# A change to a kernel

A Trainium2 kernel in Tile for eight cores. Each change is traced through the code before it is run; then its result is given, and at the end why.

## The inputs

From the reference program:

~~~python
D_MODEL = 2048
BATCH = 1
SEQ = 256
DEPTH = 1
HEAD_DIM = 128
A_HEADS = 12
DILATED_PATTERNS = ((128, 1), (512, 4), (2048, 16))
B_HEADS = 8
M_HEADS = 4
M_HEAD_DIM = 256
MEM_LEN = 256
A_WIDTH = A_HEADS * HEAD_DIM
B_WIDTH = B_HEADS * HEAD_DIM
M_WIDTH = M_HEADS * M_HEAD_DIM
N_BRANCH = 3
BLK = 128
REL_BUCKETS = 32
REL_MAX_DIST = 2048
EPS = 1e-6
IN_WIDTHS = (A_WIDTH, A_WIDTH, A_WIDTH, A_WIDTH,
             B_WIDTH, B_WIDTH, B_WIDTH, B_WIDTH, B_HEADS,
             M_WIDTH, M_WIDTH, N_BRANCH * D_MODEL)
IN_COLS = 4 * A_WIDTH + 4 * B_WIDTH + B_HEADS + 2 * M_WIDTH + N_BRANCH * D_MODEL
kernel_name = "hybrid_gated_dilated_fox_memory_block"
_drawn_inputs = setup_float32
def setup_float32(seed: int = 0) -> dict:
    key = jax.random.key(0)
    ks = jax.random.split(key, 20)
    f32 = jnp.float32
    def gain(k, shape):
        return 1.0 + 0.02 * jax.random.normal(k, shape, f32)
    return {
        "x": jax.random.normal(ks[0], (BATCH, SEQ, D_MODEL), f32),
        "mem": jax.random.normal(ks[1], (BATCH, MEM_LEN, D_MODEL), f32),
        "norm_g": gain(ks[2], (DEPTH, D_MODEL)),
        "mem_norm_g": gain(ks[3], (DEPTH, D_MODEL)),
        "w_in": jax.random.normal(ks[4], (DEPTH, D_MODEL, IN_COLS), f32) * D_MODEL ** -0.5,
        "b_forget": jnp.linspace(2.0, 6.0, B_HEADS, dtype=f32)[None]
                    + 0.1 * jax.random.normal(ks[5], (DEPTH, B_HEADS), f32),
        "b_gate": 0.02 * jax.random.normal(ks[6], (DEPTH, N_BRANCH, D_MODEL), f32),
        "rel_bias": 0.1 * jax.random.normal(ks[7], (REL_BUCKETS, A_HEADS), f32),
        "q_norm_a": gain(ks[8], (DEPTH, HEAD_DIM)),
        "k_norm_a": gain(ks[9], (DEPTH, HEAD_DIM)),
        "q_norm_b": gain(ks[10], (DEPTH, HEAD_DIM)),
        "k_norm_b": gain(ks[11], (DEPTH, HEAD_DIM)),
        "q_norm_m": gain(ks[12], (DEPTH, M_HEAD_DIM)),
        "k_norm_m": gain(ks[13], (DEPTH, M_HEAD_DIM)),
        "w_mem_kv": jax.random.normal(ks[14], (DEPTH, D_MODEL, 2 * M_WIDTH), f32) * D_MODEL ** -0.5,
        "w_proj_a": jax.random.normal(ks[15], (DEPTH, A_WIDTH, D_MODEL), f32) * A_WIDTH ** -0.5,
        "w_proj_b": jax.random.normal(ks[16], (DEPTH, B_WIDTH, D_MODEL), f32) * B_WIDTH ** -0.5,
        "w_proj_m": jax.random.normal(ks[17], (DEPTH, M_WIDTH, D_MODEL), f32) * M_WIDTH ** -0.5,
        "w_out": jax.random.normal(ks[18], (DEPTH, D_MODEL, D_MODEL), f32) * D_MODEL ** -0.5,
    }
def setup_float32(seed=0):
    import zlib
    import numpy as np
    out = dict(_drawn_inputs(seed))
    spreads = {}
    factors = {'norm_g': 8.0,
     'mem_norm_g': 8.0,
     'b_gate': 8.0,
     'rel_bias': 8.0,
     'q_norm_a': 8.0,
     'k_norm_a': 8.0,
     'q_norm_b': 8.0,
     'k_norm_b': 8.0,
     'q_norm_m': 8.0,
     'k_norm_m': 8.0}
    for name, (base, spread) in spreads.items():
        noise = np.random.default_rng([zlib.crc32(name.encode()), seed]).standard_normal(out[name].shape)
        drawn = base * np.exp(spread * noise) if base else spread * noise
        out[name] = __import__('jax').numpy.asarray(drawn.astype(out[name].dtype))
    for name, factor in factors.items():
        out[name] = (out[name] * factor).astype(out[name].dtype)
    return out
def setup_inputs():
    return {k: jnp.asarray(v).astype(jnp.bfloat16) for k, v in setup_float32(0).items()}
~~~

## The kernel

This version passes the check below. Parts that the changes do not touch are left out, as marked.

~~~python
import math
import numpy as np
import ml_dtypes
from concourse import bass, mybir
from concourse.masks import make_identity
from concourse.replica_groups import get_cc_xor_peer_info
BF = mybir.dt.bfloat16
HF = mybir.dt.float16
F32 = mybir.dt.float32
ALU = mybir.AluOpType
ACTF = mybir.ActivationFunctionType
AX = mybir.AxisListType
GROUPS = [list(range(8))]
NEG = -1.0e30
MASK = -60000.0
EPS = 1e-6
KT = 16
def input_shard_spec():
    return {}
def _bias_basis():
    d = 255 - np.arange(512)
    dc = np.maximum(d, 1).astype(np.float32)
    large = 16 + (np.log(dc / np.float32(16)) / np.float32(math.log(128)) * 16).astype(np.int32)
    bucket = np.where(d < 16, np.maximum(d, 0), np.minimum(large, 31))
    m = ((d >= 0) & (d <= 128)).astype(int) + ((d >= 0) & (d % 4 == 0)) + ((d >= 0) & (d % 16 == 0))
    out = np.zeros((34, 512), np.float32)
    for y in range(512):
        if m[y] > 0:
            out[bucket[y], y] = 1.0
    ln = np.where(m > 0, np.log(np.maximum(m, 1)), NEG).astype(np.float32)
    hi = ln.astype(ml_dtypes.bfloat16).astype(np.float32)
    out[32] = hi
    out[33] = np.where(m > 0, ln - hi, 0.0)
    return out.astype(ml_dtypes.bfloat16)
def kernel(tc, ins, outs):
    nc = tc.nc
# ... lines 37 to 39 left out
    p = pid // 2
    x, mem = ins["x"][0], ins["mem"][0]
    w_in, w_kv = ins["w_in"][0], ins["w_mem_kv"][0]
    def inline(name, arr):
        return nc.inline_tensor(arr.view(np.uint8), name=name).bitcast(BF)
    oh_d = inline("c_oh", _bias_basis())
    scr_f = nc.dram_tensor("scr_f", [3, 384], HF)
    scr_r = nc.dram_tensor("scr_r", [256], F32)
    from contextlib import ExitStack
    PE, ACT, DVE, POOL, SP = (
        mybir.EngineType.PE,
        mybir.EngineType.Activation,
        mybir.EngineType.DVE,
        mybir.EngineType.Pool,
        mybir.EngineType.SP,
    )
    with ExitStack() as es:
        pool = es.enter_context(tc.sbuf_pool(name="sbuf", bufs=1))
        acc = es.enter_context(tc.psum_pool(name="acc", bufs=4))
        tpp = es.enter_context(tc.psum_pool(name="tpp", bufs=2))
        att = es.enter_context(tc.psum_pool(name="att", bufs=2))
        es.enter_context(tc.manual_schedule(engines={PE, ACT, DVE, POOL, SP}))
        gp = nc.gpsimd
        def new_acc():
            return acc.tile([128, 512], F32, name="acc", tag="acc")
        def new_acc_h():
            return acc.tile([128, 1024], HF, name="acch", tag="acc")
        def new_att_h():
            return att.tile([128, 1024], BF, name="atth", tag="att")
        def new_tp(dt):
            return tpp.tile([128, 512 if dt == F32 else 1024], dt, name="tp", tag="tp")
        def new_att():
            return att.tile([128, 512], F32, name="att", tag="att")
        wv = w_in.rearrange("(kt p) c -> p kt c", p=128)
        kvv = w_kv.rearrange("(kt p) c -> p kt c", p=128)
        xv = x.rearrange("(t p) c -> p t c", p=128)
        xs = pool.tile([128, 2, 2048], BF, name="xs")
        ms = pool.tile([32, 2048], BF, name="ms")
        msn = pool.tile([32, 2048], HF, name="msn")
        tri = pool.tile([128, 5, 128], BF, name="tri")
        flip = pool.tile([128, 128], BF, name="flip")
        xres = pool.tile([128, 2, 256], BF, name="xres")
        RING = 14
        PACE = 4
        FREE = 12
        SLOT = 2304
        flight = []
        st = dict(next=0, issued=0, used=0)
        def paced(inst):
            if len(flight) >= FREE + PACE:
                tc.add_manual_dep(
# ... lines 91 to 95 left out
            if st.get("after"):
                tc.add_manual_dep(
                    inst.ins,
                    st["after"].ins.name,
                    mybir.DependencyInfo(mybir.DependencyClass.Sync, mybir.DependencyReason.DATA),
                    reason="the broadcast goes first",
                )
            flight.append(inst)
        chunks = []
        loaded = {}
        def ring(nk, n, parts, late=0):
            chunks.append((nk, n, parts, late))
        def plain(f):
            chunks.append(f)
        def load_x(c, eng=nc.sync):
            paced(eng.dma_start(out=xs[:, :, c * 512 : (c + 1) * 512], in_=xv[:, :, c * 512 : (c + 1) * 512]))
# ... lines 112 to 129 left out
        AK = ((0, 6), (6, 11), (11, 16))
# ... lines 131 to 135 left out
        GORD = (1, 0, 2)
        for b in GORD:
            for h in range(2):
# ... lines 139 to 142 left out
                )
        def wcols(name, k0, k1):
            return lambda: ins[name][0].rearrange("(kt p) c -> p kt c", p=128)[:, k0:k1, bass.ds(pid * 256, 256)]
        ring(8, 256, [(0, 256, wcols("w_proj_b", 0, 8))])
# ... lines 147 to 160 left out
        held = []
        def want():
            st["used"] += 1
            prefetch()
            return loaded[st["used"] - 1]
        def prefetch():
            while st["next"] < len(chunks) and (st["issued"] < max(st["used"], 1) - 1 + RING or callable(chunks[st["next"]])):
                ch = chunks[st["next"]]
                st["next"] += 1
                if callable(ch):
                    ch()
                    continue
                nk, n, parts, late = ch
                tile = pool.tile([128, SLOT], BF, name="W", tag="W", bufs=RING)
                v = tile[:, 0 : nk * n].rearrange("p (k n) -> p k n", k=nk)
                cuts = (0, nk) if len(parts) > 1 else (0, nk // 2, nk)
                for i, (o, w, f) in enumerate(parts):
                    def load(o=o, w=w, f=f, v=v, cuts=cuts):
                        for k0, k1 in zip(cuts, cuts[1:]):
                            paced(nc.sync.dma_start(out=v[:, k0:k1, o : o + w], in_=f()[:, k0:k1, :]))
                    if i < len(parts) - late:
                        load()
                    else:
                        held.append(load)
                loaded[st["issued"]] = v
                st["issued"] += 1
        ident = pool.tile([128, 128], BF, name="ident")
        make_identity(nc, ident[:])
        sm = pool.tile([46, 128], BF, name="sm")
# ... lines 190 to 192 left out
        tab = pool.tile([34, 12], BF, name="tab")
        gp.memset(tab[:], 1.0)
        gp.dma_start(out=tab[0:32, :], in_=ins["rel_bias"][:, :])
        oh = pool.tile([34, 384], BF, name="oh")
        gp.dma_start(out=oh[:], in_=oh_d[:, bass.ds(128 - r * 128, 384)])
        bfb = pool.tile([128, 8], BF, name="bfb")
        gp.dma_start(out=bfb[:], in_=ins["b_forget"][0].partition_broadcast(128))
        gp.dma_start(out=sm[32:33, :], in_=ins["q_norm_a"][:, :])
        gp.dma_start(out=sm[33:34, :], in_=ins["k_norm_a"][:, :])
        gp.dma_start(out=sm[34:35, :], in_=ins["q_norm_b"][:, :])
        gp.dma_start(out=sm[35:36, :], in_=ins["k_norm_b"][:, :])
        gp.dma_start(out=sm[36:38, :], in_=ins["q_norm_m"][0].rearrange("(a b) -> a b", b=128))
        gp.dma_start(out=sm[38:40, :], in_=ins["k_norm_m"][0].rearrange("(a b) -> a b", b=128))
        gp.dma_start(out=sm[16:32, :], in_=ins["mem_norm_g"][0].rearrange("(a b) -> a b", b=128))
        for b in range(3):
            gp.dma_start(
                out=sm[40 + 2 * b : 42 + 2 * b, :],
                in_=ins["b_gate"][0, b, bass.ds(pid * 256, 256)].rearrange("(j c) -> j c", c=128),
            )
        eF = pool.tile([128, 2, 2, 8, 128], BF, name="eF")
        gp.memset(eF[:, :, :, 1:, :], 0.0)
        for blk, val in ((0, 1.0), (1, 1.0), (2, 0.0), (3, 0.0), (4, NEG)):
            gp.memset(tri[:, blk, :], val)
        for blk, sign, val in ((0, -1, 0.0), (3, 1, NEG)):
            gp.affine_select(
                out=tri[:, blk, :],
                in_=tri[:, blk, :],
                compare_op=ALU.is_ge,
                fill=val,
                base=0,
                pattern=[[-sign, 128]],
                channel_multiplier=sign,
            )
        gp.memset(flip[:], 0.0)
        gp.affine_select(
            out=flip[:],
            in_=flip[:],
            compare_op=ALU.not_equal,
            fill=1.0,
            base=-127,
            pattern=[[1, 128]],
            channel_multiplier=1,
        )
        SC = 32.0
        eps_x = pool.tile([128, 1], F32, name="eps_x")
        nc.vector.memset(eps_x[:], EPS / SC / SC)
        eps_h = pool.tile([128, 1], F32, name="eps_h")
        nc.vector.memset(eps_h[:], EPS)
        warm = pool.tile([128, 512], BF, name="warm")
        nc.vector.memset(warm[:], 0.0)
        def rsqrt(name, ss, n, mul, eps):
            y = pool.tile([128, n], F32, name=f"rq_{name}")
            nc.scalar.activation(y[:], ss, ACTF.Ln, scale=mul, bias=eps[:])
            nc.scalar.activation(y[:], y[:], ACTF.Exp, scale=-0.5)
            return y
        wps = new_att()
        for _ in range(4):
            nc.tensor.matmul(wps[:], warm[:, 0:128], warm[:], start=True, stop=True)
        cols = pool.tile([128, 46], F32, name="cols")
        identh = pool.tile([128, 128], HF, name="identh")
        nc.vector.tensor_copy(identh[:], ident[:])
        junk = pool.tile([128, 2048], BF, name="junk")
        xT = pool.tile([128, KT, 256], HF, name="xT")
        mT = pool.tile([128, 256, KT], HF, name="mT")
        mT1 = pool.tile([128, 32, KT], HF, name="mT1")
        def transposed(k0, n):
            ps = new_tp(BF)
            if k0 == 0:
                small = new_att_h()
                nc.tensor.transpose(small[:, 0:16], sm[0:16, :], ident[0:16, 0:16])
                nc.vector.tensor_scalar(cols[:, 0:16], small[:, 0:16], 1.0 / SC, None, ALU.mult)
            v = ps[:].rearrange("p (k t) -> p k t", k=4)
            for kk in range(n):
                for t in range(2):
                    nc.tensor.transpose(
                        v[:, kk, t * 128 : t * 128 + 128],
                        xs[:, t, (k0 + kk) * 128 : (k0 + kk) * 128 + 128],
                        ident[:],
                    )
            w = 1 if k0 == 0 else 2
            for kk in range(0, n, w):
                k = k0 + kk
                g = cols[:, k : k + w].unsqueeze(2).to_broadcast([128, w, 256])
                nc.vector.tensor_tensor(xT[:, k : k + w, :], v[:, kk : kk + w], g, ALU.mult)
        G = {
            "a": pool.tile([128, 7, 384], HF, name="G_a"),
            "b": pool.tile([128, 7, 256], HF, name="G_b"),
            "m": pool.tile([128, 7, 256], HF, name="G_m"),
        }
        slotF = [0, 6]
        slotS = [1, 2]
        def evac(eng, dst, src, rs):
            if eng == "v":
                nc.vector.tensor_scalar(dst, src, rs, None, ALU.mult)
            else:
                nc.scalar.activation(dst, src, ACTF.Copy, scale=rs)
        def slot(nm, s):
            return G[nm][:, s, :]
        def exchange(nm):
            g = G[nm]
            with tc.collective(
                replica_groups=GROUPS, shared_outs=[g[:, 3:6, :]], sems=1, alternate_barrier_sems=True
            ) as cc:
                (recv,) = cc.sems
                for arm in tc.SwitchCoreId([mybir.EngineType.Pool], n=128):
                    peer = get_cc_xor_peer_info(arm.logical, 1, node_id_4=arm.node_id_4)
                    rr = arm.logical % 2
                    m = peer.peer_dma_mask
                    kw = dict(remote_sem=recv, pid=peer.peer_pid, routing_id=peer.peer_routing_id, dma_engine_mask=m)
                    cc.remote_dma(g[:, 3, :], g[:, 6 - 6 * rr, :], **kw)
                    cc.remote_dma(g[:, 4:6, :], g[:, 1:3, :], **kw)
                    cc.wait_inc(recv, 2 * m.bit_count(), acquire=[g[:, 3:6, :]])
        def broadcast(dst, src):
            with tc.collective(replica_groups=GROUPS, shared_outs=[dst], sems=1) as cc:
                inc = cc.remote_dma_broadcast_einops(dst, src, remote_sem=cc.sems[0], repeat="R p f -> S p R f")
                cc.wait_inc(cc.sems[0], inc, acquire=[dst])
        frow = pool.tile([3, 384], HF, name="frow")
        T_A = pool.tile([128, 3, 256], HF, name="T_A")
        def bias_a():
            psf = new_att()
            tabm = pool.tile([34, 3], BF, name="tabm")
            nc.vector.tensor_copy(tabm[:], tab[:, bass.ds(p * 3, 3)])
            nc.tensor.matmul(psf[0:3, 0:384], tabm[:], oh[:], start=True, stop=True)
            nc.vector.tensor_scalar(frow[:], psf[0:3, 0:384], MASK, None, ALU.max)
        aB = [new_acc() for _ in range(2)]
        ssx = pool.tile([128, 2, 4], F32, name="ssx")
        def x_chunk(c):
            if c == 0:
                transposed(0, 2)
                transposed(2, 2)
            else:
                transposed(4 * c, 4)
            for t in range(2):
                nc.scalar.activation(
                    junk[:, 0:512], xs[:, t, c * 512 : c * 512 + 512], ACTF.Square, accum_out=ssx[:, t, c : c + 1]
                )
        def b_cols(W, c, n0, n1):
            for kk in range(4):
                for t in range(2):
                    nc.tensor.matmul(
                        aB[t][:, n0:n1],
                        xT[:, c * 4 + kk, t * 128 : t * 128 + 128],
                        W[:, kk, n0:n1],
                        start=c == 0 and kk == 0 and n0 == 0,
                        stop=c == 3 and kk == 3,
                    )
        ssm = pool.tile([32, 1], F32, name="ssm")
        rsm = pool.tile([32, 1], F32, name="rsm")
        def mem_stats():
            nc.scalar.activation(junk[0:32, :], ms[:], ACTF.Square, accum_out=ssm[:])
            nc.scalar.activation(rsm[:], ssm[:], ACTF.Ln, scale=1.0 / 2048, bias=eps_h[0:32, :])
            nc.scalar.activation(rsm[:], rsm[:], ACTF.Exp, scale=-0.5)
        def mem_transpose():
            ps = new_tp(HF)
            for kt in range(KT):
                nc.tensor.transpose(
                    ps[:, kt * 32 : kt * 32 + 32], msn[:, kt * 128 : kt * 128 + 128], identh[0:32, 0:32]
                )
            nc.vector.tensor_tensor(
                mT1[:].rearrange("p t k -> p k t"),
                ps[:, 0:512].rearrange("p (k t) -> p k t", k=KT),
                cols[:, 16:32].unsqueeze(2).to_broadcast([128, KT, 32]),
                ALU.mult,
            )
        prefetch()
        x_chunk(0)
        W = want()
        b_cols(W, 0, 0, 256)
        x_chunk(1)
        b_cols(W, 0, 256, 512)
        x_chunk(2)
        W = want()
        b_cols(W, 1, 0, 256)
        b_cols(W, 1, 256, 512)
        x_chunk(3)
        W = want()
        b_cols(W, 2, 0, 256)
        b_cols(W, 2, 256, 512)
        ssx2 = pool.tile([128, 2], F32, name="ssx2")
        nc.vector.tensor_reduce(ssx2[:], ssx[:], AX.X, ALU.add)
        rs_x = rsqrt("x", ssx2[:], 2, 1.0 / 2048 / SC / SC, eps_x)
        mem_stats()
        bias_a()
        b_cols(want(), 3, 0, 512)
        for t in range(2):
            evac("v", slot("b", slotF[t]), aB[t][:, 0:256], rs_x[:, t : t + 1])
            evac("s", slot("b", slotS[t]), aB[t][:, 256:512], rs_x[:, t : t + 1])
        nc.vector.tensor_scalar(msn[:], ms[:], rsm[:], None, ALU.mult)
        exchange("b")
        gp.dma_start(out=scr_f[:, :], in_=frow[:])
        gp.dma_start(out=scr_r[:].rearrange("(t p) -> p t", p=128), in_=rs_x[:])
        def small_vectors():
            pst = new_tp(BF)
            nc.tensor.transpose(pst[:, 0:46], sm[:, :], ident[0:46, 0:46])
            nc.vector.tensor_scalar(cols[:, 16:32], pst[:, 16:32], 1.0 / SC, None, ALU.mult)
            nc.vector.tensor_copy(cols[:, 32:46], pst[:, 32:46])
            for i, (a, b, s) in enumerate(((32, 33, 128), (34, 35, 128), (36, 38, 256), (37, 39, 256))):
                nc.vector.scalar_tensor_tensor(
                    gqk[:, i : i + 1], cols[:, a : a + 1], 1.0 / math.sqrt(s), cols[:, b : b + 1], ALU.mult, ALU.mult
                )
            nc.vector.tensor_scalar(bgh[:], cols[:, 40:46], 0.5, None, ALU.mult)
        gqk = pool.tile([128, 4], F32, name="gqk")
        bgh = pool.tile([128, 6], F32, name="bgh")
        rbc = pool.tile([128, 256], F32, name="rbc")
        lfe = pool.tile([128, 8, 16], HF, name="lfe")
        T_B = pool.tile([128, 2, 256], F32, name="T_B")
        def bias_b():
            lfm = pool.tile([128, 2, 2], HF, name="lfm")
            lfe0 = lfe[:, 0, :].rearrange("p (t h) -> p t h", t=2)
            nc.vector.tensor_copy(lfm[:], lfe0[:, :, bass.ds(p * 2, 2)])
            mk = tri[:].rearrange("p b c -> p (b c)")[:, bass.ds(384 - r * 128, 256)]
            psc = new_att()
            for i in range(2):
                for t in range(2):
                    nc.tensor.matmul(
                        psc[:, i * 256 + t * 128 : i * 256 + 256],
                        lfm[:, t, i : i + 1].to_broadcast([128, 128]),
                        tri[:, 0 : 2 - t, :],
                        start=t == 0,
                        stop=t == 1,
                    )
            nc.vector.tensor_tensor(
                T_B[:],
                mk.unsqueeze(1).to_broadcast([128, 2, 256]),
                psc[:].rearrange("p (h k) -> p h k", h=2),
                ALU.subtract,
            )
        everyO = {
            "a": pool.tile([128, 8, 3, 128], BF, name="eO_a"),
            "b": pool.tile([128, 8, 2, 128], BF, name="eO_b"),
            "m": pool.tile([128, 8, 2, 128], BF, name="eO_m"),
        }
        sent = {}
        coll = {}
        def send(dst, src, i):
            return coll["cc"].remote_dma_broadcast_einops(
                dst, src, remote_sem=coll["cc"].sems[i], repeat="R p f -> S p R f"
            )
        def attention(nm):
# ... lines 432 to 437 left out
            sq = pool.tile([128, 3 * n], HF, name="sq", tag="sq")
# ... lines 439 to 441 left out
            ss = pool.tile([128, 3 * nh], F32, name=f"ssh_{nm}")
# ... lines 443 to 450 left out
            V = pool.tile([128, 2, n], HF, name=f"V_{nm}")
# ... lines 452 to 455 left out
            kn = pool.tile([128, 3, n], HF, name=f"kn_{nm}")
# ... lines 457 to 462 left out
            qT = pool.tile([128, nch, 128], HF, name=f"qT_{nm}")
            kT = pool.tile([128, nch, 256], HF, name=f"kT_{nm}")
# ... lines 465 to 486 left out
            th = pool.tile([128, n], F32, name="th", tag="th", bufs=2)
# ... lines 488 to 492 left out
            P = pool.tile([128, nh * 256], HF, name=f"P_{nm}")
            den = pool.tile([128, nh], F32, name=f"den_{nm}")
            mx = pool.tile([128, nh], F32, name=f"mx_{nm}")
            srcs = []
            for h0 in range(0, nh, 2):
                hs = list(range(h0, min(h0 + 2, nh)))
                m = len(hs)
                S = new_att()
# ... lines 501 to 515 left out
                if nm == "b":
                    src = pool.tile([128, 512], F32, name="sb")
# ... lines 518 to 536 left out
            PT = pool.tile([128, nh * 256], HF, name=f"PT_{nm}")
# ... lines 538 to 542 left out
            rd = pool.tile([128, nh], F32, name=f"rd_{nm}")
            nc.vector.reciprocal(rd[:], den[:])
            sz = pool.tile([128, n], F32, name=f"sz_{nm}")
            nc.vector.tensor_tensor(sz[:], th[:], gz, ALU.mult)
            yield
            O = new_att()
            for h in range(nh):
                for t in range(2):
                    nc.tensor.matmul(
                        O[:, h * dh : h * dh + dh],
                        PT[:, h * 256 + t * 128 : h * 256 + t * 128 + 128],
                        V[:, t, h * dh : h * dh + dh],
                        start=t == 0,
                        stop=t == 1,
                    )
            og = pool.tile([128, n], BF, name=f"og_{nm}")
            for h in range(nh):
                sl = slice(h * dh, h * dh + dh)
                nc.vector.scalar_tensor_tensor(og[:, sl], O[:, sl], rd[:, h : h + 1], sz[:, sl], ALU.mult, ALU.mult)
            yield
            ps = new_tp(BF)
            for c in range(nch):
                nc.tensor.transpose(ps[:, c * 128 : c * 128 + 128], og[:, c * 128 : c * 128 + 128], ident[:])
            oT = pool.tile([128, n], BF, name=f"oT_{nm}")
            done = nc.vector.tensor_copy(oT[:], ps[:, 0:n])
            if nm == "m":
                st["after"] = done
                for load in held:
                    load()
            dst = everyO[nm][:].rearrange("p r c q -> p r (c q)")
            if nm == "b":
                broadcast(dst, oT[:])
            else:
                sent[nm] = send(dst, oT[:], "am".index(nm))
            yield
        def proj_a(s):
            aA = [new_acc() for _ in range(2)]
            for k0, k1 in AK:
                W = want()
                for kt in range(k0, k1):
                    for t in range(2):
                        nc.tensor.matmul(
                            aA[t][:, 0:384],
                            xT[:, kt, t * 128 : t * 128 + 128],
                            W[:, kt - k0, :],
                            start=kt == 0,
                            stop=kt == KT - 1,
                        )
                    if kt % 2 and kt != KT - 1:
                        yield
            for t in range(2):
                evac("vs"[t], slot("a", (slotF, slotS)[s][t]), aA[t][:, 0:384], rs_x[:, t : t + 1])
            yield
        def proj_kv():
            aK = [new_acc() for _ in range(2)]
            for h in range(2):
                W = want()
                for kk in range(8):
                    kt = h * 8 + kk
                    for t in range(2):
                        nc.tensor.matmul(
                            aK[t][:, 0:256],
                            mT[:, t * 128 : t * 128 + 128, kt],
                            W[:, kk, :],
                            start=kt == 0,
                            stop=kt == KT - 1,
                        )
                    if kk == 3:
                        yield
                if h == 0:
                    yield
            for t in range(2):
                evac("s", slot("m", slotS[t]), aK[t][:, 0:256], SC)
            exchange("m")
            yield
        gth = pool.tile([128, 3, 2, 256], BF, name="gth")
        gss = {}
        def gates():
            for b in GORD:
                pg = new_acc()
                for h in range(2):
                    W = want()
# ... lines 625 to 637 left out
                gs = pool.tile([128, 2, 256], F32, name=f"gs{b}")
                gss[b] = gs
                nc.vector.tensor_tensor(
                    gs[:],
                    pg[:].rearrange("p (j t) -> p j t", j=2),
                    rbc[:].unsqueeze(1).to_broadcast([128, 2, 256]),
                    ALU.mult,
                )
                yield
        def gate_tanh(b):
            for jj in range(2):
                nc.scalar.activation(
                    gth[:, b, jj, :], gss[b][:, jj, :], ACTF.Tanh, scale=0.5, bias=bgh[:, 2 * b + jj : 2 * b + jj + 1]
                )
        aM = [new_acc() for _ in range(2)]
        for h in range(2):
            W = want()
            for kk in range(8):
                kt = h * 8 + kk
                for t in range(2):
                    nc.tensor.matmul(
                        aM[t][:, 0:264],
                        xT[:, kt, t * 128 : t * 128 + 128],
                        W[:, kk, :],
                        start=kt == 0,
                        stop=kt == KT - 1,
                    )
            if h == 0:
                small_vectors()
                mem_transpose()
        at = {nm: attention(nm) for nm in "bam"}
        next(at["b"])
        next(at["b"])
        ff = pool.tile([128, 2, 8], F32, name="ff")
        for t in range(2):
            nc.vector.scalar_tensor_tensor(
                ff[:, t, :], aM[t][:, 0:8], rs_x[:, t : t + 1], bfb[:], ALU.mult, ALU.add
            )
        fa = pool.tile([128, 2, 8], F32, name="fa")
        nc.vector.scalar_tensor_tensor(fa[:], ff[:], -1.0, ff[:], ALU.mult, ALU.max)
        next(at["b"])
        nc.scalar.activation(fa[:], fa[:], ACTF.Exp, scale=-1.0)
        nc.scalar.activation(fa[:], fa[:], ACTF.Ln, bias=1.0)
        for t in range(2):
            evac("s", slot("m", slotF[t]), aM[t][:, 8:264], rs_x[:, t : t + 1])
        lfb = pool.tile([128, 2, 8], HF, name="lfb")
        nc.vector.scalar_tensor_tensor(lfb[:], ff[:], 0.0, fa[:], ALU.min, ALU.subtract)
        dmT = mT[:].rearrange("p (r t) k -> p r (t k)", r=8)
        with tc.collective(replica_groups=GROUPS, shared_outs=[lfe[:], dmT], sems=2) as cc:
            inc = [
                cc.remote_dma_broadcast_einops(d, v, remote_sem=cc.sems[i], repeat="R p f -> S p R f")
                for i, (d, v) in enumerate(
                    ((lfe[:], lfb[:].rearrange("p t h -> p (t h)")), (dmT, mT1[:].rearrange("p t k -> p (t k)")))
                )
            ]
            for i, d in enumerate((lfe[:], dmT)):
                cc.wait_inc(cc.sems[i], inc[i], acquire=[d])
        gp.dma_start(out=rbc[:], in_=scr_r[:].partition_broadcast(128))
        gp.dma_start(out=T_A[:], in_=bass.AP(scr_f, 0, [[1, 128], [384, 3], [1, 256]]))
        def step(g):
            next(g, None)
        for u in range(2):
            gp.tensor_copy(xres[:, :, u * 128 : u * 128 + 128], xs[:, :, bass.ds(pid * 128 + u * 1024, 128)])
        fa0, fa1 = proj_a(0), proj_a(1)
        kv = proj_kv()
        gt = gates()
        def play(score):
            for o in score.split():
                if o in "bam":
                    step(at[o])
                elif o[0] == "t":
                    gate_tanh(int(o[1]))
                else:
                    {"0": lambda: step(fa0), "1": lambda: step(fa1), "k": lambda: step(kv), "g": lambda: step(gt),
                     "B": bias_b, "X": lambda: exchange("a")}[o]()
        play("0 0 b b 0 0 0 B b b 0 0 0 1 b 1 b 1 b 1 1 1 1 1 X")
        play("k k a k k a g a g g g m a a g m a m a g g m a m g m a m g")
        with tc.collective(
            replica_groups=GROUPS, shared_outs=[everyO["a"][:], everyO["m"][:]], sems=2
        ) as coll["cc"]:
            play("m a g m g m g")
            for i, nm in enumerate("am"):
                coll["cc"].wait_inc(coll["cc"].sems[i], sent[nm], acquire=[everyO[nm][:]])
        W_p = {"b": [want()], "a": [want(), want()], "m": [want()]}
        W_o = [want(), want()]
        eM0 = pool.tile([128, 8, 256], BF, name="eM0")
        eM1 = [pool.tile([128, 8, 128], BF, name=f"eM1{jj}") for jj in range(2)]
        mgT = pool.tile([128, 2, 2, 128], BF, name="mgT")
        def project(nm, t, jj, pu, o):
            nch = 3 if nm == "a" else 2
            for k in range(4 * nch):
                w = W_p[nm][k // 6] if nm == "a" else W_p[nm][0]
                nc.tensor.matmul(
                    pu[:, o : o + 128],
                    w[:, k % 6 if nm == "a" else k, jj * 128 : jj * 128 + 128],
                    everyO[nm][:, 2 * (k // nch) + t, k % nch, :],
                    start=k == 0,
                    stop=k == 4 * nch - 1,
                )
        part = pool.tile([128, 2, 2, 128], F32, name="part")
        def gated(nm, t, j0, j1, pu):
            d = pool.tile([128, j1 - j0, 128], F32, name=f"mp_{nm}{t}{j0}")
            nc.vector.scalar_tensor_tensor(
                d[:],
                gth[:, "abm".index(nm), j0:j1, t * 128 : t * 128 + 128],
                1.0,
                pu[:, 0 : (j1 - j0) * 128].rearrange("p (j q) -> p j q", q=128),
                ALU.add,
                ALU.mult,
            )
            return d
        def branch_b(t):
            pu = new_acc()
            for jj in range(2):
                project("b", t, jj, pu, jj * 128)
            nc.vector.scalar_tensor_tensor(
                part[:, :, t],
                gth[:, 1, :, t * 128 : t * 128 + 128],
                1.0,
                pu[:, 0:256].rearrange("p (j q) -> p j q", j=2),
                ALU.add,
                ALU.mult,
            )
        def branch_a(t):
            pu = new_acc()
            for jj in range(2):
                project("a", t, jj, pu, jj * 128)
            d = gated("a", t, 0, 2, pu)
            nc.vector.tensor_tensor(part[:, :, t], part[:, :, t], d[:], ALU.add)
        def branch_m(t, j0, j1):
            pu = new_acc() if t == 0 else new_tp(F32)
            for jj in range(j0, j1):
                project("m", t, jj, pu, (jj - j0) * 128)
            d = gated("m", t, j0, j1, pu)
            nc.vector.tensor_tensor(mgT[:, t, j0:j1], part[:, j0:j1, t], d[:], ALU.add)
# ... lines 773 to 777 left out
        PIECES = ((0, 0), (0, 1), (1, 0), (1, 1))
        fin = pool.tile([128, 2, 256], BF, name="fin")
# ... lines 780 to 843 left out
~~~

## The check

Each version is built for the chip and then run in the instruction-level simulator with its race detector on. The run must end, and the outputs must be finite and agree with the reference within bounds. A version can fail by a data race, a semaphore race, a deadlock, NaN or inf, wrong values, a read of memory that it has not written, or a refusal by the build. The simulator fills memory that was never written with NaN and refuses most reads of bytes that still belong to an earlier tile. Tile gives a tile its slot at its first write; tiles of one tag take their slots in the order in which the code first writes them, while other ready work may be reordered; a deadlock over slots is found when the kernel is built. The race detector takes semaphore waits and drains, with what follows from them, as order. Queue order serves between TensorE's matmuls and transposes, except in the row-tile case below; on another engine it does not order a compute instruction's write after an earlier compute instruction's read, whatever the distance. It also counts as data races, when nothing orders them, two engines on one PSUM bank and 32-partition quadrant, reads included; two matmuls from different row tiles of one tiling mode into one bank and quadrant; and two Pool instructions in which different Q7 cores both read or both write the same 16 partitions, the cores being counted from each operand's start partition. A wait on an engine's compute instruction covers its earlier compute instructions. Most reads of SBUF or PSUM bytes last written under another tensor's name are refused, padding included.

## Change 1, to the kernel above

~~~diff
--- before.py
+++ after.py
@@ -43,8 +43,8 @@
     def inline(name, arr):
         return nc.inline_tensor(arr.view(np.uint8), name=name).bitcast(BF)
     oh_d = inline("c_oh", _bias_basis())
+    scr_t = nc.dram_tensor("scr_t", [128, 768], HF)
     scr_f = nc.dram_tensor("scr_f", [3, 384], HF)
-    scr_r = nc.dram_tensor("scr_r", [256], F32)
     from contextlib import ExitStack
     PE, ACT, DVE, POOL, SP = (
         mybir.EngineType.PE,
@@ -77,7 +77,6 @@
         ms = pool.tile([32, 2048], BF, name="ms")
         msn = pool.tile([32, 2048], HF, name="msn")
         tri = pool.tile([128, 5, 128], BF, name="tri")
-        flip = pool.tile([128, 128], BF, name="flip")
         xres = pool.tile([128, 2, 256], BF, name="xres")
         RING = 14
         PACE = 4
@@ -223,16 +222,6 @@
                 pattern=[[-sign, 128]],
                 channel_multiplier=sign,
             )
-        gp.memset(flip[:], 0.0)
-        gp.affine_select(
-            out=flip[:],
-            in_=flip[:],
-            compare_op=ALU.not_equal,
-            fill=1.0,
-            base=-127,
-            pattern=[[1, 128]],
-            channel_multiplier=1,
-        )
         SC = 32.0
         eps_x = pool.tile([128, 1], F32, name="eps_x")
         nc.vector.memset(eps_x[:], EPS / SC / SC)
@@ -251,6 +240,8 @@
         cols = pool.tile([128, 46], F32, name="cols")
         identh = pool.tile([128, 128], HF, name="identh")
         nc.vector.tensor_copy(identh[:], ident[:])
+        ones = pool.tile([128, 1], HF, name="ones")
+        nc.vector.memset(ones[:], 1.0)
         junk = pool.tile([128, 2048], BF, name="junk")
         xT = pool.tile([128, KT, 256], HF, name="xT")
         mT = pool.tile([128, 256, KT], HF, name="mT")
@@ -314,7 +305,7 @@
             nc.vector.tensor_copy(tabm[:], tab[:, bass.ds(p * 3, 3)])
             nc.tensor.matmul(psf[0:3, 0:384], tabm[:], oh[:], start=True, stop=True)
             nc.vector.tensor_scalar(frow[:], psf[0:3, 0:384], MASK, None, ALU.max)
-        aB = [new_acc() for _ in range(2)]
+        aBF, aBS = new_acc(), new_acc()
         ssx = pool.tile([128, 2, 4], F32, name="ssx")
         def x_chunk(c):
             if c == 0:
@@ -326,16 +317,49 @@
                 nc.scalar.activation(
                     junk[:, 0:512], xs[:, t, c * 512 : c * 512 + 512], ACTF.Square, accum_out=ssx[:, t, c : c + 1]
                 )
-        def b_cols(W, c, n0, n1):
+        def b_first(W, c):
+            for kk in range(4):
+                for jj in range(2):
+                    nc.tensor.matmul(
+                        aBF[:, jj * 256 : jj * 256 + 256],
+                        W[:, kk, jj * 128 : jj * 128 + 128],
+                        xT[:, c * 4 + kk, :],
+                        start=c == 0 and kk == 0 and jj == 0,
+                        stop=c == 3 and kk == 3 and jj == 1,
+                    )
+        def b_second(W, c):
             for kk in range(4):
                 for t in range(2):
                     nc.tensor.matmul(
-                        aB[t][:, n0:n1],
+                        aBS[:, t * 256 : t * 256 + 256],
                         xT[:, c * 4 + kk, t * 128 : t * 128 + 128],
-                        W[:, kk, n0:n1],
-                        start=c == 0 and kk == 0 and n0 == 0,
-                        stop=c == 3 and kk == 3,
-                    )
+                        W[:, kk, 256:512],
+                        start=c == 0 and kk == 0 and t == 0,
+                        stop=c == 3 and kk == 3 and t == 1,
+                    )
+        rbc = pool.tile([128, 256], F32, name="rbc")
+        def rows_of_rs():
+            rs16 = pool.tile([128, 2], HF, name="rs16")
+            nc.vector.tensor_copy(rs16[:], rs_x[:])
+            ps = new_att()
+            for t in range(2):
+                nc.tensor.matmul(
+                    ps[:, t * 128 : t * 128 + 128],
+                    rs16[:, t : t + 1].to_broadcast([128, 128]),
+                    identh[:],
+                    start=t == 0,
+                    stop=t == 1,
+                )
+            nc.vector.tensor_copy(rbc[:], ps[:, 0:256])
+        def evac_T(nm, t, c0, src):
+            m = src.shape[1]
+            tk = slice(t * 128, t * 128 + 128)
+            nc.vector.tensor_tensor(
+                G[nm][:, slotF[t], c0 * 128 : (c0 + m) * 128].rearrange("p (c q) -> p c q", q=128),
+                src[:, :, tk],
+                rbc[:, tk].unsqueeze(1).to_broadcast([128, m, 128]),
+                ALU.mult,
+            )
         ssm = pool.tile([32, 1], F32, name="ssm")
         rsm = pool.tile([32, 1], F32, name="rsm")
         def mem_stats():
@@ -357,30 +381,32 @@
         prefetch()
         x_chunk(0)
         W = want()
-        b_cols(W, 0, 0, 256)
+        b_first(W, 0)
         x_chunk(1)
-        b_cols(W, 0, 256, 512)
+        b_second(W, 0)
         x_chunk(2)
         W = want()
-        b_cols(W, 1, 0, 256)
-        b_cols(W, 1, 256, 512)
+        b_first(W, 1)
+        b_second(W, 1)
         x_chunk(3)
         W = want()
-        b_cols(W, 2, 0, 256)
-        b_cols(W, 2, 256, 512)
+        b_first(W, 2)
+        b_second(W, 2)
         ssx2 = pool.tile([128, 2], F32, name="ssx2")
         nc.vector.tensor_reduce(ssx2[:], ssx[:], AX.X, ALU.add)
         rs_x = rsqrt("x", ssx2[:], 2, 1.0 / 2048 / SC / SC, eps_x)
         mem_stats()
         bias_a()
-        b_cols(want(), 3, 0, 512)
+        W = want()
+        b_first(W, 3)
+        rows_of_rs()
+        b_second(W, 3)
         for t in range(2):
-            evac("v", slot("b", slotF[t]), aB[t][:, 0:256], rs_x[:, t : t + 1])
-            evac("s", slot("b", slotS[t]), aB[t][:, 256:512], rs_x[:, t : t + 1])
+            evac_T("b", t, 0, aBF[:].rearrange("p (c t) -> p c t", c=2))
+            evac("s", slot("b", slotS[t]), aBS[:, t * 256 : t * 256 + 256], rs_x[:, t : t + 1])
         nc.vector.tensor_scalar(msn[:], ms[:], rsm[:], None, ALU.mult)
         exchange("b")
         gp.dma_start(out=scr_f[:, :], in_=frow[:])
-        gp.dma_start(out=scr_r[:].rearrange("(t p) -> p t", p=128), in_=rs_x[:])
         def small_vectors():
             pst = new_tp(BF)
             nc.tensor.transpose(pst[:, 0:46], sm[:, :], ident[0:46, 0:46])
@@ -393,7 +419,6 @@
             nc.vector.tensor_scalar(bgh[:], cols[:, 40:46], 0.5, None, ALU.mult)
         gqk = pool.tile([128, 4], F32, name="gqk")
         bgh = pool.tile([128, 6], F32, name="bgh")
-        rbc = pool.tile([128, 256], F32, name="rbc")
         lfe = pool.tile([128, 8, 16], HF, name="lfe")
         T_B = pool.tile([128, 2, 256], F32, name="T_B")
         def bias_b():
@@ -575,23 +600,147 @@
             else:
                 sent[nm] = send(dst, oT[:], "am".index(nm))
             yield
+        def attention_t(nm):
+            g = G[nm]
+            nh = 3 if nm == "a" else 2
+            n = nh * 128
+            gi = "ab".index(nm)
+            gq = g[:, bass.ds(r * 3, 1), :].squeeze(1)
+            gk = g[:, bass.ds(r * 3 + 1, 2), :].rearrange("p s n -> p (s n)")
+            gz = g[:, bass.ds(r * 3 + 3, 1), :].squeeze(1)
+            sqs = 1.0 / 64
+            sq = pool.tile([128, 3 * n], HF, name="sq", tag="sq")
+            nc.scalar.activation(sq[:, 0:n], gq, ACTF.Square, scale=sqs)
+            ssk = pool.tile([128, 2 * nh], F32, name=f"ssk_{nm}")
+            for i in range(2 * nh):
+                sl = slice(i * 128, i * 128 + 128)
+                o = sq[:, n + i * 128 : n + i * 128 + 128]
+                if i < nh // 2:
+                    nc.scalar.activation(o, gk[:, sl], ACTF.Square, scale=sqs, accum_out=ssk[:, i : i + 1])
+                else:
+                    nc.vector.tensor_tensor_reduce(
+                        o, gk[:, sl], gk[:, sl], sqs * sqs, 0.0, ALU.mult, ALU.add, ssk[:, i : i + 1]
+                    )
+            V = pool.tile([128, 2, n], HF, name=f"V_{nm}")
+            qT = pool.tile([128, n], HF, name=f"qT_{nm}")
+            yield
+            rsk = rsqrt(f"k{nm}", ssk[:], 2 * nh, 1.0 / 128 / sqs / sqs, eps_h)
+            ssq = new_tp(F32)
+            for h in range(nh):
+                nc.tensor.matmul(ssq[:, h : h + 1], sq[:, h * 128 : h * 128 + 128], ones[:], start=h == 0, stop=h == nh - 1)
+            yield
+            kn = pool.tile([128, 2, n], HF, name=f"kn_{nm}")
+            knf = kn[:].rearrange("p s n -> p (s n)")
+            for i in range(2 * nh):
+                sl = slice(i * 128, i * 128 + 128)
+                nc.vector.tensor_scalar(knf[:, sl], gk[:, sl], rsk[:, i : i + 1], None, ALU.mult)
+            rsq = rsqrt(f"q{nm}", ssq[:, 0:nh], nh, 1.0 / 128 / sqs / sqs, eps_h)
+            yield
+            nc.vector.tensor_scalar(qT[:], gq, gqk[:, gi : gi + 1], None, ALU.mult)
+            kT = pool.tile([128, nh, 256], HF, name=f"kT_{nm}")
+            ps = new_tp(HF)
+            for c in range(nh):
+                for t in range(2):
+                    nc.tensor.transpose(
+                        ps[:, c * 256 + t * 128 : c * 256 + t * 128 + 128],
+                        kn[:, t, c * 128 : c * 128 + 128],
+                        identh[:],
+                    )
+            nc.scalar.copy(kT[:].rearrange("p c q -> p (c q)"), ps[:, 0 : 2 * n])
+            nc.vector.tensor_copy(V[:], g[:, bass.ds(4 - r * 3, 2), :])
+            yield
+            th = pool.tile([128, n], F32, name="th", tag="th", bufs=2)
+            nc.vector.tensor_scalar(th[:], gz, -80.0, None, ALU.max)
+            nc.scalar.activation(th[:], th[:], ACTF.Exp, scale=-1.0)
+            nc.scalar.activation(th[:], th[:], ACTF.Ln, bias=1.0)
+            nc.scalar.activation(th[:], th[:], ACTF.Exp, scale=-1.0)
+            yield
+            P = pool.tile([128, n * 2], HF, name=f"P_{nm}")
+            den = pool.tile([128, nh], F32, name=f"den_{nm}")
+            mx = pool.tile([128, nh], F32, name=f"mx_{nm}")
+            L = pool.tile([128, nh, 256], F32, name=f"L_{nm}")
+            T = T_A if nm == "a" else T_B
+            for h0 in range(0, nh, 2):
+                h1 = min(h0 + 2, nh)
+                S = new_att()
+                for h in range(h0, h1):
+                    o = (h - h0) * 256
+                    nc.tensor.matmul(S[:, o : o + 256], qT[:, h * 128 : h * 128 + 128], kT[:, h, :], start=True, stop=True)
+                    nc.vector.scalar_tensor_tensor(
+                        L[:, h, :], S[:, o : o + 256], rsq[:, h : h + 1], T[:, h, :], ALU.mult, ALU.add
+                    )
+                nc.vector.tensor_reduce(mx[:, h0:h1], L[:, h0:h1, :], AX.X, ALU.max, negate=True)
+            yield
+            rd = pool.tile([128, nh], F32, name=f"rd_{nm}")
+            for h in range(nh):
+                sl = slice(h * 256, h * 256 + 256)
+                nc.scalar.activation(
+                    P[:, sl], L[:, h, :], ACTF.Exp, bias=mx[:, h : h + 1], accum_out=den[:, h : h + 1]
+                )
+                nc.vector.reciprocal(rd[:, h : h + 1], den[:, h : h + 1])
+                nc.vector.tensor_scalar(P[:, sl], P[:, sl], rd[:, h : h + 1], None, ALU.mult)
+            yield
+            ps = new_tp(HF)
+            for i in range(2 * nh):
+                nc.tensor.transpose(ps[:, i * 128 : i * 128 + 128], P[:, i * 128 : i * 128 + 128], identh[:])
+            PT = pool.tile([128, nh * 256], HF, name=f"PT_{nm}")
+            nc.vector.tensor_copy(PT[:, 0:512], ps[:, 0:512])
+            if nh == 3:
+                nc.scalar.copy(PT[:, 512:], ps[:, 512 : nh * 256])
+            sz = pool.tile([128, n], F32, name=f"sz_{nm}")
+            nc.vector.tensor_tensor(sz[:], th[:], gz, ALU.mult)
+            yield
+            O = new_att()
+            for h in range(nh):
+                for t in range(2):
+                    nc.tensor.matmul(
+                        O[:, h * 128 : h * 128 + 128],
+                        V[:, t, h * 128 : h * 128 + 128],
+                        PT[:, h * 256 + t * 128 : h * 256 + t * 128 + 128],
+                        start=t == 0,
+                        stop=t == 1,
+                    )
+            oT = pool.tile([128, n], BF, name=f"oT_{nm}")
+            nc.vector.tensor_tensor(oT[:], O[:, 0:n], sz[:], ALU.mult)
+            dst = everyO[nm][:].rearrange("p r c q -> p r (c q)")
+            if nm == "b":
+                broadcast(dst, oT[:])
+            else:
+                sent[nm] = send(dst, oT[:], 0)
+            yield
         def proj_a(s):
             aA = [new_acc() for _ in range(2)]
             for k0, k1 in AK:
                 W = want()
                 for kt in range(k0, k1):
-                    for t in range(2):
-                        nc.tensor.matmul(
-                            aA[t][:, 0:384],
-                            xT[:, kt, t * 128 : t * 128 + 128],
-                            W[:, kt - k0, :],
-                            start=kt == 0,
-                            stop=kt == KT - 1,
-                        )
+                    if s == 0:
+                        for jj in range(3):
+                            nc.tensor.matmul(
+                                aA[jj // 2][:, jj % 2 * 256 : jj % 2 * 256 + 256],
+                                W[:, kt - k0, jj * 128 : jj * 128 + 128],
+                                xT[:, kt, :],
+                                start=kt == 0 and jj % 2 == 0,
+                                stop=kt == KT - 1 and jj > 0,
+                            )
+                    else:
+                        for t in range(2):
+                            nc.tensor.matmul(
+                                aA[t][:, 0:384],
+                                xT[:, kt, t * 128 : t * 128 + 128],
+                                W[:, kt - k0, :],
+                                start=kt == 0,
+                                stop=kt == KT - 1,
+                            )
                     if kt % 2 and kt != KT - 1:
                         yield
+            if s == 0:
+                for t in range(2):
+                    evac_T("a", t, 0, aA[0][:].rearrange("p (c t) -> p c t", c=2))
+                    evac_T("a", t, 2, aA[1][:, 0:256].unsqueeze(1))
+                yield
+                return
             for t in range(2):
-                evac("vs"[t], slot("a", (slotF, slotS)[s][t]), aA[t][:, 0:384], rs_x[:, t : t + 1])
+                evac("vs"[t], slot("a", slotS[t]), aA[t][:, 0:384], rs_x[:, t : t + 1])
             yield
         def proj_kv():
             aK = [new_acc() for _ in range(2)]
@@ -665,7 +814,7 @@
             if h == 0:
                 small_vectors()
                 mem_transpose()
-        at = {nm: attention(nm) for nm in "bam"}
+        at = {"b": attention_t("b"), "a": attention_t("a"), "m": attention("m")}
         next(at["b"])
         next(at["b"])
         ff = pool.tile([128, 2, 8], F32, name="ff")
@@ -692,8 +841,11 @@
             ]
             for i, d in enumerate((lfe[:], dmT)):
                 cc.wait_inc(cc.sems[i], inc[i], acquire=[d])
-        gp.dma_start(out=rbc[:], in_=scr_r[:].partition_broadcast(128))
-        gp.dma_start(out=T_A[:], in_=bass.AP(scr_f, 0, [[1, 128], [384, 3], [1, 256]]))
+        gp.dma_start(
+            out=bass.AP(scr_t, 127 * 768, [[256, 3], [-768, 128], [1, 256]]),
+            in_=bass.AP(scr_f, 0, [[384, 3], [1, 128], [1, 256]]),
+        )
+        gp.dma_start(out=T_A[:], in_=scr_t[:, :].rearrange("q (h k) -> q h k", h=3))
         def step(g):
             next(g, None)
         for u in range(2):
@@ -710,8 +862,8 @@
                 else:
                     {"0": lambda: step(fa0), "1": lambda: step(fa1), "k": lambda: step(kv), "g": lambda: step(gt),
                      "B": bias_b, "X": lambda: exchange("a")}[o]()
-        play("0 0 b b 0 0 0 B b b 0 0 0 1 b 1 b 1 b 1 1 1 1 1 X")
-        play("k k a k k a g a g g g m a a g m a m a g g m a m g m a m g")
+        play("0 0 b b 0 0 0 B b 0 0 b 0 1 b 1 b 1 1 1 1 1 1 X")
+        play("k k a k k a g a g g g m a a g m a m a g g m a m g m m g")
         with tc.collective(
             replica_groups=GROUPS, shared_outs=[everyO["a"][:], everyO["m"][:]], sems=2
         ) as coll["cc"]:
~~~

### Trace

1. Hunks in order.
   - `scr_t` [128,768] HF is added in DRAM; `scr_r` and `flip` go.
   - `ones` [128,1] HF is new.
   - `aB` becomes `aBF, aBS` (tag acc, two slots as before).
   - `b_cols` is split into `b_first` (output transposed) and `b_second`.
   - `rbc` moves up and is filled by `rows_of_rs` (tag att) instead of DMA. `evac_T` is new.
   - `attention_t` replaces `attention` for a and b. `proj_a(0)` becomes transposed.
   - `T_A` is loaded through `scr_t`. The scores change.

2. Accumulation flags in `aBF`. The first matmul (c=0, kk=0, jj=0) has start and clears the whole bank's bits over four quadrants. jj=1 writes columns 256:512 without start, finds the bits clear and overwrites. Later trips add. The Trainium skill's PSUM page allows this idiom for disjoint columns. `aBS` does the same with t. `proj_a(0)`: `aA[0]` starts at jj=0 (jj%2==0), and jj=1 overwrites; `aA[1]` starts at jj=2, columns 0:256. The stop flag falls on jj=1 and jj=2 at kt=15. Sound.

3. Shapes. `b_first`: stationary `W[:, kk, 128 cols]`, BF; moving `xT[:, k, :]` 256, HF; output [128 features, 256 tokens]. The old code mixed HF and BF in the other roles, and both are 2-byte. The `evac_T` source for b is [128,2,256], so m=2 and the destination is 0:256 as (c q). For a, c0=0 gives 0:256 and c0=2 gives 256:384, with `aA[1][:, 0:256].unsqueeze(1)` of shape [128,1,256] and `src.shape[1]`=1. These fit. Only one input is in PSUM; `rbc` is SBUF.

4. Does `rbc` hold rs along the free axis? `rs16` column broadcast as lhsT [128 k,128 m], times identity [k,n], gives out[m,n]=rs[n]. t=0 start, t=1 overwrites columns 128:256. Is its value safe in fp16? rs_x = (ss/2048/SC² + eps/SC²)^-0.5 = 32 times the inverse rms, about 32. `xT` carries 1/SC, so this is finite, with rounding of about 2^-11. `gates` reads the same `rbc` name, now written earlier. The removed DMA has no other reader of `scr_r` in print.

5. Slots of tag att: `rows_of_rs` is written after `psf` in `bias_a`, and `psf` is read by the `frow` copy. Two slots rotate: wps, small, psf, ps, then `psc` and S. Each is consumed before the third is written in code order. Tag acc: aBF, aBS, then `aM` (2), then `proj_a(0)` (2), which needs aBF and aBS released by their evacuations. These precede in program order. Then `proj_a(1)` takes aM's slots, read in the `ff` and evac lines. Fine.

6. Generator steps of `attention_t`, yields numbered: 1 squares; 2 rsk and ssq; 3 kn and rsq; 4 qT, kT, V; 5 th; 6 scores; 7 P; 8 PT, sz; 9 O and send. Three `next(at["b"])` precede the play; the first play has b's at "b b", "b", "b", "b", "b". Counted in "0 0 b b 0 0 0 B b 0 0 b 0 1 b 1 b 1 1 ...": b b, b, b, b, b = 6. Total 9. `B` comes after step 5 and before step 6, which reads `T_B`. The broadcast at 9 is reached.

7. `a` steps: the second play "k k a k k a g a g g g m a a g m a m a g g m a m g m m g" has a at 1,2,3,4,5,6,7,8: eight. The last score "m a g m g m g" has one, the ninth, inside `with tc.collective ... as coll["cc"]`. `send` at 9 therefore finds `coll["cc"]`. m: second play m, m, m, m, m, m = 6 (after "g g g", after "a a g", after "a", after "g g", after "a", then "g m m g" adds two).

8. Recounting m token by token: "k k a k k a g a g g g m(1) a a g m(2) a m(3) a g g m(4) a m(5) g m(6) m(7) g". The old score had m at "g m a a g m a m a g g m a m g m a m g", seven also. Step 7's six is corrected to seven. The a count: a1, a2, a3, a4, a5 ("a a"), a6 ("m a m"), a7 ("a g g"), a8 ("a m g"). Checking: "a","a","a" before "g g g" is 3; "a a" 5; "m a" 6; "m a g g" 7; "m a m g" 8. Eight holds. g count: "g","g g g","g","g g","g","g" = 9, as in the old score.

9. `proj_a(0)` steps: yields at kt=1,3,..,13 (7), then one after evacuation: 8 steps needed. Zeros in play: 0 0, 0 0 0, 0 0, 0 = 8. `proj_a(1)`: eight needed; ones: 1, 1, 1 1 1 1 1 1 = 8. "0 1 b 1 b 1 1 1 1 1 1 X" gives 1+1+6=8. `X` follows. Both slots F and S are written before the exchange.

10. Exchange content. For r=0 the core sends slot 6−6rr = 6 (second token block's F) and slots 1:3 into peer slots 3 and 4:6. For r=0: gq slot 0, gk slots 1:3, gz slot 3 (received), V slots 4:6. For r=1: gq slot 3 received, gk slots 4:6 received, gz slot 6 own, V `4-3`=1:3 own. Even cores' F columns are q and second columns k; odd cores' are gate and v. gz is transposed as F, V is token-major as S. Consistent with transposed q and z. Stationary uses fit: S = qT^T kT with qT [d, q] raw times the per-partition gain `gqk`, which is by d. Right.

11. Range in HF. q raw = x·g_norm·w with norm_g near 8, so q rms is about 8. `Square` with scale 1/64: (8/64)² ≈ 0.016; the 128-sum is about 2. `rsq` scale 1/128/sqs² restores the mean square. `qT` = q·gqk, with gqk ≈ 64/11.3 ≈ 5.7, giving about 45, peaks near 250: inside fp16. kn is about 1. S·rsq+T matches. `ssq` matmul: lhsT sq head [128 d,128 q], ones [128,1], giving [q,1]; start only for h=0, others overwrite. `rsq` Ln reads PSUM with eps bias. T_A reaches MASK −60000 in fp16, and L is F32.

12. k's squares: `i < nh // 2` is one on ScalarE, the rest by `tensor_tensor_reduce(o, in0, in1, scale, scalar, op0, op1, accum)`. Output sq·k² ≈ 0.016, fine. sqs²·k² sums match the scale. For i=0, accumulators from two engines go into different columns of `ssk`. `sq` is tag "sq" with bufs=1; shapes 768/1152 halves. The b tile's reader `ssq` matmul is at step 2, before a's first write. Legal on that reading; argument order cannot be confirmed from print.

13. `P` normalised: exp ≤ 1, accumulated `den`, `rd`, then `tensor_scalar` in place with the same start and width: elementwise, no partial overlap. P is HF and V HF, so O = V^T PT gives [d, q], written per h to 128 columns. Each h's start clears the bank's bits, but head h−1 has already finished both t passes; data survive. `oT` = O·sz with sz [d,q]: the transposed layout `everyO` wanted before. `sz` uses `th`·gz, F32.

14. Is the accumulation in HF allowed? `accum_out` targets are F32. `ps = new_tp(HF)` has 1024 columns; 2n=768 and nh*256=768 fit. Transposes write HF as identh's dtype. In-bank transposes clear bits only, and no group is open there.

15. `T_A` path: `scr_t` destination starts at 127*768 with dims [256,3],[-768,128],[1,256]: q row 127−j, column h*256+k gets scr_f[h, j+k]. Max source index 127+255=382 < 384; minimum destination 0+; maximum 127*768+767=98303, in bounds. The old bias used j order and a flip matrix in attention; T_A[q] = frow[127−q+k]. With `d = 255−y` and `oh` offset 128−128r, d = 255−(128−128r)−(127−q+k) = 128r+q−k. Right for q at block r. Each element is named once, so the overlapping-write warning does not apply; the source overlap is a read. Both DMAs are HF to HF.

16. Do `scr_f` write, `scr_t` write and `T_A` read have order? All are on the gpsimd queue, which gives no completion order by itself. Bass tensors `scr_f` and `scr_t` are tracked by Tile for read-after-write, and the old path relied on the same `bass.AP(scr_f, ...)` dependency. The negative step is the new part: the tracked range must cover rows 0..127. Its bytes run from offset 127*768 downward; the second DMA reads the whole tensor. Does an overlap test with a negative step miss rows 0..126? Even a tracker that used only the starting row upward would see row 127 overlap, yielding a dependency on the whole instruction. A semaphore on a DMA at 16 covers all its data.

17. Is a DMA outer dim of 3 a problem? k divides 3: slower, not illegal. Descriptors: 3×128 runs of 512 B, far below limits. Scheduling of gpsimd between the collectives is in place of two old DMAs.

18. Space: `flip` (256 B) goes; `L_a` 3072, `L_b` 2048, minus the old buffers sb 2048, og and others. Growth is small, total not formable.

19. `flip` could remain in left-out lines: lines 432 to 542 of `attention` may use it for nm "a" only. `attention("m")` still runs; a flip use under `nm == "a"` is not reached, and Python resolves the name lazily. attention is partly left out, so this is not guessed. `send(...,0)` for a and "am".index("m")=1 stay paired with the two sems.

20. Weighing: flags, step counts, slots and layouts close. The riskiest new access is the reversed `scr_t` write followed by the whole-tensor `T_A` read; `scr_t[:, :]` overlaps the written row and orders it. No fault is found; the remaining doubt is the negative-step DMA and `tensor_tensor_reduce` in the build. A pass is forecast.

Verdict before the run: it passes the check (chance of passing: 70 in 100).

### Result

The version passed the check.

## Why change 1 passed

A near version read memory that it had not written, or went out of bounds:

~~~text
concourse.bass_interp.WorkerFailure: Worker process crashed during simulation: 1 (exit code 1), 2 (exit code 1), 3 (exit code 1), 4 (exit code 1), 5 (exit code 1), 6 (exit code 1), 8 (exit code 1)
Worker 1 raised RuntimeError: Attempt to read data for sbuf tensor G_a_177 (id: 27) accessed memory that's uninitialized
(The other workers' errors are in this exception's `raised`, and on stderr.)
~~~

From that version to this one:

~~~diff
--- before.py
+++ after.py
@@ -863,5 +863,5 @@
                     {"0": lambda: step(fa0), "1": lambda: step(fa1), "k": lambda: step(kv), "g": lambda: step(gt),
                      "B": bias_b, "X": lambda: exchange("a")}[o]()
-        play("0 0 b b 0 0 0 B b 0 0 b 0 1 b 1 b 1 1 1 1 1 X")
+        play("0 0 b b 0 0 0 B b 0 0 b 0 1 b 1 b 1 1 1 1 1 1 X")
         play("k k a k k a g a g g g m a a g m a m a g g m a m g m m g")
         with tc.collective(
~~~

One place to break is the hand-written score, because `proj_a` does its work only as often as `play` steps it. Each `proj_a` generator yields at kt = 1, 3, 5, 7, 9, 11 and 13, which is seven steps. Only the eighth step runs kt = 14 and 15 and then the evacuation: `evac_T` into slots 0 and 6 in `proj_a(0)`, and in `proj_a(1)` `evac("vs"[t], slot("a", slotS[t]), ...)`, which writes slots 1 and 2 of `G["a"]`.

The passing line `play("0 0 b b 0 0 0 B b 0 0 b 0 1 b 1 b 1 1 1 1 1 1 X")` holds eight `0` and eight `1`. Slots 0, 6, 1 and 2 are therefore all written before `X` calls `exchange("a")`.

The near version has one `1` fewer, seven in all, so `fa1` stops at the yield after kt = 13 and slots 1 and 2 stay unwritten. The exchange then sends `g[:, 1:3, :]`, and the simulator refuses a read of uninitialised `G_a_177`. The message names the tensor but not the instruction; that send is the likely first read. The deciding rules are the yield counts in the code and, from the check's text, the failure of a version that reads memory it has not written.

The other generator on that line also fits: three `next(at["b"])` and six `b` make the nine steps of `attention_t`, and `B` comes before the sixth, which reads `T_B`.

On a chip. No chip run of this version is shown, and a pass in the simulator leaves that open.

The trace in hindsight. The forecast was right. Step 9 decided it: eight steps needed per `proj_a`, eight `0` and eight `1` present, with `X` after them; the recount agrees, and the near version fails on exactly this count.

Step 7 is false at "= 6 (": the second score steps m seven times, as step 8 corrects.

Step 15's "a flip matrix in attention" and step 19's supposed use of `flip` rest on left-out lines. Step 16's account of what a tracker would see is a guess about the builder. Step 12 left the argument order of `tensor_tensor_reduce` open.

The result settles, for the simulator, the reversed `scr_t` write, its ordering before the `T_A` read, and that reduce call. Step 20 ranked `scr_t` as riskiest; the near failure was in the score.

To carry over. When a change rewrites a generator or the score string that steps it, count the yields up to its last write and count its tokens before the first reader of that buffer.
